# A change to a kernel

A Trainium2 kernel in raw Bass. Each change is traced through the code before it is run; then its result is given, and at the end why.

## The inputs

From the reference program:

~~~python
D_MODEL = 2048
BATCH = 1
SEQ = 256
DEPTH = 1
DEC_BATCH = 8
DEC_SEQ = 1
PAST_LEN = 2048
PAGE_SIZE = 128
HEAD_DIM = 64
ATTN_WIDTH = D_MODEL // 2
N_HEADS = ATTN_WIDTH // HEAD_DIM
N_KV_HEADS = N_HEADS // 4
GROUP = N_HEADS // N_KV_HEADS
Q_DIM = N_HEADS * HEAD_DIM
KV_DIM = N_KV_HEADS * HEAD_DIM
CONV_DIM = D_MODEL - ATTN_WIDTH
CONV_WIDTH = 3
MIX_DIM = Q_DIM + CONV_DIM
IN_DIM = Q_DIM + 2 * KV_DIM + 3 * CONV_DIM
WINDOW = 128
BLOCK = 128
NUM_BUCKETS = 32
MAX_DISTANCE = 128
N_META = 16
D_FF = ((8 * D_MODEL // 3 + 255) // 256) * 256
RMS_EPS = 1e-6
SCALE = HEAD_DIM ** -0.5
kernel_name = "hymba_swa_shortconv_step"
_drawn_inputs = setup_inputs
def setup_inputs(seed: int = 0) -> dict:
    key = jax.random.key(seed)
    ks = jax.random.split(key, 20)
    W_BUF = min(WINDOW, PAST_LEN)
    nrm = jax.random.normal
    return {
        "x_prompt": nrm(ks[0], (BATCH, SEQ, D_MODEL), jnp.float32),
        "x_sample": nrm(ks[1], (DEC_BATCH, DEC_SEQ, D_MODEL), jnp.float32),
        "cache_k": nrm(ks[2], (DEPTH, DEC_BATCH, W_BUF, N_KV_HEADS, HEAD_DIM), jnp.float32),
        "cache_v": nrm(ks[3], (DEPTH, DEC_BATCH, W_BUF, N_KV_HEADS, HEAD_DIM), jnp.float32),
        "state_conv": nrm(ks[4], (DEPTH, DEC_BATCH, CONV_WIDTH - 1, CONV_DIM), jnp.float32),
        "meta_tokens": nrm(ks[5], (N_META, D_MODEL), jnp.float32),
        "rel_bias": 0.5 * nrm(ks[6], (NUM_BUCKETS, N_HEADS), jnp.float32),
        "w_in": nrm(ks[7], (DEPTH, D_MODEL, IN_DIM), jnp.float32) * D_MODEL ** -0.5,
        "conv_w": nrm(ks[8], (DEPTH, CONV_WIDTH, CONV_DIM), jnp.float32) * CONV_WIDTH ** -0.5,
        "attn_sinks": nrm(ks[9], (DEPTH, N_HEADS), jnp.float32),
        "w_out": nrm(ks[10], (DEPTH, MIX_DIM, D_MODEL), jnp.float32) * MIX_DIM ** -0.5,
        "norm_pre_mix": 1.0 + 0.05 * nrm(ks[11], (DEPTH, D_MODEL), jnp.float32),
        "norm_post_mix": 1.0 + 0.05 * nrm(ks[12], (DEPTH, D_MODEL), jnp.float32),
        "norm_pre_ffn": 1.0 + 0.05 * nrm(ks[13], (DEPTH, D_MODEL), jnp.float32),
        "norm_post_ffn": 1.0 + 0.05 * nrm(ks[14], (DEPTH, D_MODEL), jnp.float32),
        "w_gate": nrm(ks[15], (DEPTH, D_MODEL, D_FF), jnp.float32) * D_MODEL ** -0.5,
        "w_up": nrm(ks[16], (DEPTH, D_MODEL, D_FF), jnp.float32) * D_MODEL ** -0.5,
        "w_down": nrm(ks[17], (DEPTH, D_FF, D_MODEL), jnp.float32) * D_FF ** -0.5,
    }
def setup_inputs(seed=0):
    import zlib
    import numpy as np
    out = dict(_drawn_inputs(seed))
    spreads = {}
    factors = {'attn_sinks': 8.0}
    for name, (base, spread) in spreads.items():
        noise = np.random.default_rng([zlib.crc32(name.encode()), seed]).standard_normal(out[name].shape)
        drawn = base * np.exp(spread * noise) if base else spread * noise
        out[name] = __import__('jax').numpy.asarray(drawn.astype(out[name].dtype))
    for name, factor in factors.items():
        out[name] = (out[name] * factor).astype(out[name].dtype)
    return out
~~~

## The kernel

This version passes the check below. Parts that the changes do not touch are left out, as marked.

~~~python
from contextlib import ExitStack
import concourse.bass as bass
from concourse import mybir
F32 = mybir.dt.float32
F32R = mybir.dt.float32r
ALU = mybir.AluOpType
ACT = mybir.ActivationFunctionType
AX = mybir.AxisListType
RADD = bass.bass_isa.ReduceOp.add
P = 128
D = 2048
SEQ = 256
N_META = 16
NP = SEQ + N_META
ND = 8
N = NP + ND
HEAD = 64
HEADS = 16
KVH = 4
GROUP = HEADS // KVH
WINDOW = 128
CONV = 1024
BUCKETS = 32
FF = 5632
IN = 4608
EPS = 1e-6
MASKED = -1e30
T0 = N_META
M = N - T0
U0 = T0 - 2
NU = N - U0
ALL, WANTED = slice(0, N), slice(T0, N)
KEYS_A = T0 + P
OUT_BLOCKS = [(0, P), (P, P), (2 * P, ND)]
KT = D // P
FT = FF // P
CT = CONV // P
RING = 4
NA = 3
NB = 4
ORDER = [4, 5, 6, 0, 1, 2, 3, 7]
NC = len(ORDER)
DC = FT // 2
K_ORDER = [2 * c + j for c in ORDER for j in range(2)]
K_ORDER = [2 * c + j for c in ORDER for j in range(2)]
K_ORDER = [2 * c + j for c in ORDER for j in range(2)]
K_ORDER = [2 * c + j for c in ORDER for j in range(2)]
K_ORDER = [2 * c + j for c in ORDER for j in range(2)]
K_ORDER = [2 * c + j for c in ORDER for j in range(2)]
K_ORDER = [2 * c + j for c in ORDER for j in range(2)]
K_ORDER = [2 * c + j for c in ORDER for j in range(2)]
QKV_TURNS = 2
CONV_TURNS = 4
FF_TURNS = FT // NB
C_QKV = 0
C_CONV = C_QKV + QKV_TURNS * 2 * NC
C_OUT = C_CONV + CONV_TURNS * 2 * NC
C_FF = C_OUT + 4 * NC
C_DOWN = C_FF + FF_TURNS * 2 * NC
C_END = C_DOWN + 4 * DC
BLOCKS = [(0, 128), (128, 128), (256, N - 256)]
V_PRE_MIX, V_POST_MIX, V_PRE_FFN, V_POST_FFN, V_CONV = 0, KT, 2 * KT, 3 * KT, 4 * KT
NVEC = V_CONV + 3 * CT
EXT = SEQ + 2 + 3 * ND
LEAD = 4
X_BANKS = [3, 4, 5, 7]
BIAS_AT, KCT_AT = 10, 18
BIAS_N = 384
def mixer_kernel(nc, x_prompt, x_sample, cache_k, cache_v, state_conv, meta_tokens, rel_bias, w_in,
# ... lines 70 to 73 left out
    with ExitStack() as ctx:
        def sem(name):
            return ctx.enter_context(nc.semaphore(name))
        def place(name, shape, start, dt=F32):
            size = 4
            for s in shape[1:]:
                size *= s
            end = start + -(-size // 32) * 32
            assert end <= nc.sbuf_usable_end, (name, end)
            return nc.alloc_sbuf_tensor_at(name, shape, dt, offset=start), end
        e = -(-nc.sbuf_base // 32) * 32
        ident, e = place("ident", [P, P], e)
        ones, e = place("ones", [P, P], e)
        vec, e = place("vec", [P, NVEC], e)
        rstd, e = place("rstd", [P, N], e)
        eps, e = place("eps", [P, 1], e)
        stat3, e = place("stat3", [P, 8], e)
        resid, operand = place("resid", [P, KT, N], e)
        op_hi, e = place("op_hi", [P, KT, N], operand, F32R)
        op_lo, e = place("op_lo", [P, KT, N], e, F32R)
        raw, e = place("raw", [P, RING, 2, 512], e)
        w_hi, e = place("w_hi", [P, RING, 1024], e, F32R)
        w_lo, area = place("w_lo", [P, RING, 1024], e, F32R)
        h_hi, e = place("h_hi", [P, FT, M], area, F32R)
        h_lo, e = place("h_lo", [P, FT, M], e, F32R)
        gate, e = place("gate", [P, NB, M], e)
        up, keep = place("up", [P, NB, M], e)
        kv_rows, e = place("kv_rows", [P, 4 * P], keep)
        kv_dec, e = place("kv_dec", [ND, 4 * P], e)
        conv_rows, e = place("conv_rows", [2 + ND, CONV], e)
        yT, yT_end = place("yT", [P, KT, M], operand)
        y_sq, e = place("y_sq", [P, NB, M], yT_end)
        y_acc, e = place("y_acc", [P, NB, M], e)
        y_root, e = place("y_root", [P, M], e)
        rows_out, e = place("rows_out", [P, 2, D], area)
        dec_y, e = place("dec_y", [P, KT, ND], e)
        dec_rows_y, e = place("dec_rows_y", [P, P], e)
# ... lines 111 to 132 left out
        rows_in, _ = place("rows_in", [P, 3, D], attn)
# ... lines 134 to 139 left out
        nmax, e = place("nmax", [P, 12], e)
        den, e = place("den", [P, 12], e)
        esk, e = place("esk", [P, 12], e)
        pt, e = place("pt", [P, 3, 512], e)
        pt_m, e = place("pt_m", [N_META, 512], e)
        qd, e = place("qd", [P, 2, ND, 2 * GROUP], e)
        sd, e = place("sd", [P, P + 1], e)
        sd_own8, e = place("sd_own8", [P, ND], e)
        sdt, e = place("sdt", [P, P], e)
        sd_own, e = place("sd_own", [ND, P], e)
        pd, e = place("pd", [P, P], e)
        pd_own, e = place("pd_own", [ND, P], e)
        dstat, e = place("dstat", [P, 8], e)
        sinks_m, e = place("sinks_m", [P, HEADS], e)
        assert e <= keep
        x_sq, _ = place("x_sq", [P, D], area)
        kc, _ = place("kc", [P, ND, 2 * P], conv_area)
        vec_rows, e = place("vec_rows", [NVEC, P], zb_area)
        state_rows, e = place("state_rows", [2 * ND, CONV], e)
        bias_sb, e = place("bias_sb", [HEADS, BIAS_N], e)
        assert e <= after_zb
        mixT, e = place("mixT", [P, KT, M], after_zb)
        sq, e = place("sq", [P, NB, M], max(e, attn))
        acc4, e = place("acc4", [P, NB, M], e)
        root, e = place("root", [P, M], e)
        inv, e = place("inv", [P, M], e)
        tmp, e = place("tmp", [P, 2, 2, M], e)
        assert e <= keep
        x_diag, _ = place("x_diag", [P, 3, P], after_zb)
        ps = ctx.enter_context(nc.psum_tensor("ps", [P, 8, 512], F32))
        raw_landed = [sem(f"raw_landed{s}") for s in range(RING)]
        hi_ready = sem("hi_ready")
        lo_ready = sem("lo_ready")
        chunk_used = sem("chunk_used")
        x_in = [sem(f"x_in{b}") for b in range(3)]
        ident_in, const_in, vec_in, table_in = sem("ident_in"), sem("const_in"), sem("vec_in"), sem("table_in")
        kcache_in, state_in, sink_in, vcache_in = sem("kcache_in"), sem("state_in"), sem("sink_in"), sem("vcache_in")
        filled = sem("filled")
        vec_done, vec_out, table_d_ready = sem("vec_done"), sem("vec_out"), sem("table_d_ready")
        rel_done, rel_out, rel_stored, hankel_in = sem("rel_done"), sem("rel_out"), sem("rel_stored"), sem("hankel_in")
        xt_done, xt_out, x_squared = sem("xt_done"), sem("xt_out"), sem("x_squared")
        op_hi_ready, op_lo_ready = sem("op_hi_ready"), sem("op_lo_ready")
        rms_ready, inv_ready, diag_ready, bcast_done = sem("rms_ready"), sem("inv_ready"), sem("diag_ready"), sem("bcast_done")
        rstd_ready = sem("rstd_ready")
        z_out = sem("z_out")
        bias_done, bias_out = sem("bias_done"), sem("bias_out")
        kct_done, kct_out = sem("kct_done"), sem("kct_out")
        kv_done, kv_out, kd_ready = sem("kv_done"), sem("kv_out"), sem("kd_ready")
        state_done, state_out = sem("state_done"), sem("state_out")
        zeroed, q_staged, k_staged, v_staged, qd_staged = (sem("zeroed"), sem("q_staged"), sem("k_staged"),
# ... lines 190 to 212 left out
        class Own:
            def __init__(self, engine, semaphore):
                self.engine, self.semaphore, self.n, self.turn = engine, semaphore, 0, 0
            def link(self, instruction):
                instruction.then_inc(self.semaphore, 1)
                self.n += 1
                self.engine.wait_ge(self.semaphore, self.n + self.turn)
            def begin(self, turn, per_turn):
                self.turn, self.mark, self.per = turn * per_turn, self.n, per_turn
            def end(self, turns):
                assert self.n - self.mark == self.per, (self.n - self.mark, self.per)
                self.turn, self.n = 0, self.mark + turns * self.per
        def each(ap, shape):
            return ap.unsqueeze(1).broadcast_to(shape)
        def heads4(ap):
            return ap.rearrange("p (h k) -> p h k", h=GROUP)
        def at(ap, i):
            return ap[:, bass.ds(i, 1)].rearrange("p a n -> p (a n)")
        block = ctx.enter_context(nc.Block())
        @block.sync
        def _(sp):
            sp.dma_start(rows_in[N_META:P, 0, :], x_prompt[0, 0:P - N_META, :]).then_inc(x_in[0], 16)
            sp.dma_start(rows_in[0:N_META, 0, :], meta_tokens).then_inc(x_in[0], 16)
            sp.dma_start(rows_in[0:N_META, 2, :], x_prompt[0, SEQ - N_META:SEQ, :]).then_inc(x_in[2], 16)
            sp.dma_start(rows_in[N_META:N_META + ND, 2, :], x_sample[:, 0, :]).then_inc(x_in[2], 16)
            sp.dma_start(rows_in[:, 1, :], x_prompt[0, P - N_META:2 * P - N_META, :]).then_inc(x_in[1], 16)
            def load(n, slot, src, dst, turn=0):
                sp.wait_ge(lo_ready, n + 1 + turn)
                sp.dma_start(dst, src).then_inc(raw_landed[slot], 16)
            def rows_of(w, chunk, col, width):
                return w[chunk * 2 * P:(chunk + 1) * 2 * P, bass.ds(col, width)].rearrange(
                    "(j p) n -> p j n", p=P)
            for c in range(QKV_TURNS * 2 * NC):
                if c == 2 * RING:
                    sp.wait_ge(rel_out, 1)
                    sp.dma_start(bias_rows, bias_sb[:]).then_inc(rel_stored, 16)
                if c == RING + 2:
                    sp.dma_start(state_rows[:], state_conv[0].rearrange("b t c -> (b t) c")).then_inc(state_in, 16)
                if c == 10:
                    sp.wait_ge(rel_stored, 16)
                    sp.wait_ge(xt_done, KT)
                    sp.wait_ge(x_squared, 3)
                    sp.dma_start(hankel[:], bass.AP(bias_rows.tensor, 0, [[1, P], [BIAS_N, HEADS], [1, 2 * P]])).then_inc(hankel_in, 16)
                if c == 12:
                    sp.dma_start(kc[:], cache_k[0].rearrange("b t h d -> t b (h d)")).then_inc(kcache_in, 16)
                if c == 25:
                    sp.dma_start(vc[:], cache_v[0].rearrange("b t h d -> t b (h d)")).then_inc(vcache_in, 16)
                load(C_QKV + c, c % RING, rows_of(w_in[0], ORDER[c % NC], 1152 - 384 * (c // NC), 384),
                     raw[:, c % RING, :, 0:384])
            parts = w_in[0][:, IN - 3 * CONV:IN].rearrange("k (a n) -> k a n", a=3)
            with sp.Fori(0, CONV_TURNS) as turn:
                for c in range(2 * NC):
                    chunk = ORDER[c % NC]
                    sp.wait_ge(lo_ready, C_CONV + c + 1 + turn * (2 * NC))
                    for j in range(2):
                        k = 2 * chunk + j
                        sp.dma_start(raw[:, c % RING, j, 0:384].rearrange("p (a n) -> p a n", a=3),
                                     parts[k * P:k * P + P, :, bass.ds(turn * (2 * P) + c // NC * P, P)]
                                     ).then_inc(raw_landed[c % RING], 16)
            def column(turn, width, k):
                return (turn + turn) * (width // 2) if k == 0 else turn * width
# ... lines 274 to 277 left out
            def ffn_loads(turn):
                for c in range(2 * NC):
                    w = (w_gate, w_up)[c // NC][0]
                    load(C_FF + c, c % RING, rows_of(w, ORDER[c % NC], column(turn, 512, ORDER[c % NC]), 512),
                         raw[:, c % RING], turn * (2 * NC))
# ... lines 283 to 305 left out
            for i in range(8):
                q, t = i // 2, i % 2 * P
                cols = slice(512 * q, 512 * q + 512)
                sp.wait_ge(yt_act, i + 1)
                sp.dma_start(y_prompt[0, t:t + P, cols], rows_out[:, i % 2, cols]).then_inc(stored, 16)
            sp.wait_ge(yt_dve, 1)
            sp.dma_start(y_sample[:, 0, :].rearrange("t (k p) -> k t p", k=KT),
# ... lines 313 to 315 left out
        def _(pe):
            def tr(out, in_):
                n = in_.shape[0]
                return nc.tensor.transpose(out, in_, ident[0:n, 0:n])
            def chunk(slot, tiles, bank, k0, moving_hi, moving_lo, first, last, out, cols):
                for m in range(tiles):
                    for j in range(2):
                        col = (j * tiles + m) * P
                        hi, lo = w_hi[:, slot, col:col + P], w_lo[:, slot, col:col + P]
                        for i, (w, x) in enumerate(((hi, moving_hi), (hi, moving_lo), (lo, moving_hi))):
                            mm = nc.tensor.matmul(ps[:, bank + m, out], w, x[:, k0 + j, cols],
                                                  start=first and j == 0 and i == 0,
                                                  stop=last and j == 1 and i == 2)
                return mm
            def project(n, c, slot, tiles, bank, out, cols, turn=0):
                pe.wait_ge(lo_ready, RING + n + 1 + turn)
                mm = chunk(slot, tiles, bank, 2 * ORDER[c], op_hi, op_lo, c == 0, c == NC - 1, out, cols)
                mm.then_inc(chunk_used, 1)
            def spread(scratch, bank):
                pe.wait_ge(diag_ready, 1)
                nc.tensor.matmul(ps[:, bank, 0:2 * P], ones[:], scratch[:, 0:2, :], start=True, stop=True)
                nc.tensor.matmul(ps[:, bank, 2 * P:N], ones[:], scratch[:, 2, 0:N - 2 * P], start=True, stop=True).then_inc(bcast_done, 1)
            pe.wait_ge(ident_in, 16)
            pe.wait_ge(vec_in, 80)
            tr(ps[:, 7, 0:NVEC], vec_rows[:]).then_inc(vec_done, 1)
            def transpose_x(i):
                k = K_ORDER[i]
                if i >= 4:
                    pe.wait_ge(op_lo_ready, i - 3)
                for blk, (t, size) in enumerate(BLOCKS):
                    if i == 0:
                        pe.wait_ge(x_in[blk], 16 if blk == 1 else 32)
                    mm = tr(ps[:, X_BANKS[i % 4], t:t + size], rows_in[0:size, blk, k * P:k * P + P])
                mm.then_inc(xt_done, 1)
            pe.wait_ge(vec_out, 1)
            for i in range(4):
                transpose_x(i)
            for c in range(QKV_TURNS * 2 * NC):
                if c < NC:
                    pe.wait_ge(op_lo_ready, 2 * c + 2)
                wanted = ALL if c < 2 * NC else WANTED
                project(C_QKV + c, c % NC, c % RING, NA, NA * (c // NC % 2), wanted, wanted)
                for i in range(2 * c + 4, min(2 * c + 6, KT)):
                    transpose_x(i)
                if c == 1:
                    pe.wait_ge(table_in, 32)
                    pe.wait_ge(filled, 4)
# ... lines 363 to 513 left out
            with pe.Fori(0, 2) as turn:
                for c in range(2 * NC):
                    if c < NC:
                        pe.wait_ge(op_lo_ready, KT + (1 if c < 3 else 2 if c < 7 else 3))
                    project(C_OUT + c, c % NC, c % RING, NB, NB * (c // NC), slice(0, M), WANTED, turn * (2 * NC))
            def token_sums(k, total, last, bank):
                pe.wait_ge(acc_ready, k)
                nc.tensor.matmul(ps[:, bank, 0:M], ones[:], total[:, 0, :], start=True, stop=False)
                for m in range(NB):
                    if m % 2 == 0:
                        pe.wait_ge(sq_ready, 5 * (k - 1) + 4 + m // 2)
                    mm = nc.tensor.matmul(ps[:, bank, 0:M], ones[:], last[:, m, :], start=False, stop=m == NB - 1)
                mm.then_inc(sums_done, 1)
# ... lines 527 to 540 left out
            with pe.Fori(0, 2) as turn:
                for c in range(2 * DC):
# ... lines 543 to 550 left out
                    chunk(c % RING, NB, NB * (c // DC), 2 * k, h_hi, h_lo, k == 0, k == DC - 1,
                          slice(0, M), slice(0, M)).then_inc(chunk_used, 1)
            token_sums(2, y_acc, y_sq, 0)
            pe.wait_ge(y_out, 4)
            for i in range(8):
                q, t = i // 2, i % 2 * P
                if i % 2 == 0:
                    pe.wait_ge(y_ready_pool, q + 1)
                    pe.wait_ge(y_ready_dve, q + 1)
                for m in range(NB):
                    mm = tr(ps[:, i, m * P:m * P + P], yT[:, NB * q + m, t:t + P])
                mm.then_inc(yt_done, 1)
            pe.wait_ge(dec_y_ready, 1)
            pe.wait_ge(yt_act, 1)
            tr(ps[:, 0, 0:P], dec_y[:].rearrange("p k t -> p (k t)")).then_inc(yt_done, 1)
        @block.gpsimd
        def _(pool):
            own = Own(pool, pool_own)
            nc.gpsimd.memset(stat3[:, 6:7], 0.0).then_inc(lo_ready, RING)
            nc.gpsimd.memset(cw[:], 0.0).then_inc(chunk_used, RING)
            own.link(nc.gpsimd.memset(eps[:], EPS))
            nc.gpsimd.memset(stat3[:, 7:8], -0.5).then_inc(filled, 1)
            nc.gpsimd.memset(stat3[:, 0:3], 1.0).then_inc(filled, 1)
            pool.wait_ge(filled, 2)
            nc.gpsimd.memset(table[BUCKETS:BUCKETS + 1, :], 1.0).then_inc(filled, 1)
            pool.wait_ge(filled, 3)
            nc.gpsimd.memset(ones[:], 1.0).then_inc(filled, 1)
            pool.wait_ge(filled, 4)
            pool.dma_start(onehot_s[:], onehot).then_inc(table_in, 16)
            pool.dma_start(table[0:BUCKETS, :], rel_bias).then_inc(table_in, 16)
            pool.dma_start(flip[:], squares[1]).then_inc(const_in, 16)
            pool.dma_start(masks[:], row_masks).then_inc(const_in, 16)
            pool.dma_start(sink[:], attn_sinks[0:1, :].broadcast_to([P, HEADS])).then_inc(sink_in, 16)
            pool.wait_ge(rms_ready, 1)
            nc.gpsimd.tensor_tensor(stat3[:, 3:6], stat3[:, 0:3], stat3[:, 7:8].broadcast_to([P, 3]),
                                    ALU.pow).then_inc(inv_ready, 1)
            def stage_k(g):
                nc.gpsimd.tensor_copy(ks[:], at(kd, g)).then_inc(k_staged, 1)
            def stage_v(g):
                for half in range(2):
                    nc.gpsimd.tensor_copy(vs[:, 0:2, half, :], vd[:, 0:2, bass.ds(g * HEAD, HEAD)]).then_inc(v_staged, 1)
                    nc.gpsimd.tensor_copy(vs[0:16, 2, half, :], vd[0:16, 2, bass.ds(g * HEAD, HEAD)]).then_inc(v_staged, 1)
            def tap_of(i):
                return cw[:, i:i + 1].broadcast_to([P, EXT - 2])
            def conv_tile(j, half):
                pool.wait_ge(zb_ready, j + 1)
                g, c, h = (zb[:, half, i, :] for i in range(3))
# ... lines 598 to 611 left out
                nc.gpsimd.tensor_tensor(out[:, 0:SEQ], acc[:, 0:SEQ], g[:, 2:SEQ + 2], ALU.mult)
                nc.gpsimd.tensor_tensor(out[:, SEQ:M], acc[:, SEQ + 2:EXT - 2:3], g[:, SEQ + 2:NU], ALU.mult).then_inc(conv_done, 1)
            CONV_LINKS = 9
            pool.wait_ge(bias_done, HEADS // 2)
# ... lines 616 to 642 left out
            conv_tile(CT - 1, 1)
            def square_sums(k, total, scratch):
                base = 5 * (k - 1)
                pool.wait_ge(sq_ready, base + 2)
                nc.gpsimd.tensor_tensor(total[:], total[:], scratch[:], ALU.add).then_inc(pool_sums, 1)
                pool.wait_ge(pool_sums, 2 * k - 1)
                pool.wait_ge(sq_ready, base + 3)
                nc.gpsimd.tensor_tensor(total[:], total[:], scratch[:], ALU.add).then_inc(pool_sums, 1)
                pool.wait_ge(pool_sums, 2 * k)
                own.link(nc.gpsimd.tensor_tensor(total[:, 0:2, :], total[:, 0:2, :], total[:, 2:4, :], ALU.add))
                nc.gpsimd.tensor_tensor(total[:, 0, :], total[:, 0, :], total[:, 1, :], ALU.add).then_inc(acc_ready, 1)
            square_sums(1, acc4, sq)
            for n in range(NC):
                pool.wait_ge(scaled, n + 1)
                pair = slice(K_ORDER[2 * n], K_ORDER[2 * n] + 2)
                nc.gpsimd.tensor_tensor(resid[:, pair, WANTED], tmp[:, n % 2], resid[:, pair, WANTED], ALU.add).then_inc(resid_ready, 1)
            for i in range(1, 4):
                pool.wait_ge(rsq_ready, 2 * i + 2)
                nc.gpsimd.tensor_tensor(acc4[:], acc4[:], sq[:], ALU.add).then_inc(rsum, 1)
                pool.wait_ge(rsum, i)
            own.link(nc.gpsimd.tensor_tensor(acc4[:, 0:2, :], acc4[:, 0:2, :], acc4[:, 2:4, :], ALU.add))
# ... lines 664 to 676 left out
            for q in range(4):
                pool.wait_ge(y_scaled, 2 * q + 1)
                pair = slice(NB * q, NB * q + 2)
                nc.gpsimd.tensor_tensor(yT[:, pair, :], yT[:, pair, :], resid[:, pair, WANTED], ALU.add).then_inc(y_ready_pool, 1)
        @block.scalar
        def _(act):
            act.dma_start(ident[:], squares[0]).then_inc(ident_in, 16)
            for i, gain in enumerate((norm_pre_mix, norm_post_mix, norm_pre_ffn, norm_post_ffn)):
                act.dma_start(vec_rows[KT * i:KT * i + KT, :], gain[0].rearrange("(t p) -> t p", p=P)).then_inc(vec_in, 16)
            act.dma_start(vec_rows[V_CONV:NVEC, :], conv_w[0].rearrange("i (j p) -> (i j) p", p=P)).then_inc(vec_in, 16)
            def split(n, slot, size, loads, turn=0, turn_loads=0):
                act.wait_ge(raw_landed[slot], 16 * loads + turn_loads)
                act.wait_ge(chunk_used, n + 1 + turn)
                nc.scalar.activation(w_hi[:, slot, 0:size].rearrange("p (j n) -> p j n", j=2),
                                     raw[:, slot, :, 0:size // 2], ACT.Copy).then_inc(hi_ready, 1)
            def loads_to(n):
                a, b = C_CONV // RING, C_OUT // RING
                done = n // RING + 1
                return done + min(max(done - a, 0), b - a)
            def square_x(blk, done):
                size = BLOCKS[blk][1]
                act.wait_ge(x_in[blk], 16 if blk == 1 else 32)
                if done:
                    act.wait_ge(x_squared, done)
                nc.scalar.activation(x_sq[0:size, :], rows_in[0:size, blk, :], ACT.Square,
                                     accum_out=stat3[0:size, blk:blk + 1]).then_inc(x_squared, 1)
            act.wait_ge(filled, 4)
            nc.scalar.activation(stat3[:, 6:7], ones[:, 0:1], ACT.Square)
            square_x(0, 0)
            act.wait_ge(vec_out, 1)
            for n in range(NC):
                for i in (2 * n, 2 * n + 1):
                    k = K_ORDER[i]
                    act.wait_ge(xt_done, i + 1)
                    nc.scalar.activation(op_hi[:, k, :], ps[:, X_BANKS[i % 4], 0:N], ACT.Copy,
                                         scale=vec[:, V_PRE_MIX + k:V_PRE_MIX + k + 1]).then_inc(op_hi_ready, 1)
                    nc.scalar.activation(resid[:, k, :], ps[:, X_BANKS[i % 4], 0:N], ACT.Copy).then_inc(xt_out, 1)
                split(n, n % RING, 768, loads_to(n))
                if n in (2, 5):
                    square_x(*((2, 1) if n == 2 else (1, 2)))
            def stage_q(g):
                for e in range(2):
                    part = slice(HEAD * e, HEAD * e + HEAD)
                    nc.scalar.activation(qs[part, e:GROUP:2, :], zT[part, bass.ds(g * 2, 2), T0:NP], ACT.Copy).then_inc(q_staged, 1)
            for c in range(NC - RING, QKV_TURNS * 2 * NC):
                split(c + RING, c % RING, 768, loads_to(c + RING))
                if KCT_AT <= c < KCT_AT + 4:
                    i = c - KCT_AT
                    act.wait_ge(kct_done, i + 1)
                    nc.scalar.activation(kct[:, 2 * i:2 * i + 2, :, :].rearrange("p b r k -> p (b r k)"),
                                         ps[:, 6 + i % 2, :], ACT.Copy).then_inc(kct_out, 1)
                if c == 23:
                    act.wait_ge(z_out, 2)
                    for a in range(2):
                        for half in range(2):
                            nc.scalar.activation(kd[HEAD * half:HEAD * half + HEAD, a:KVH:2, :],
                                                 zT[HEAD * a:HEAD * a + HEAD, 8:10, 0:NP], ACT.Copy,
                                                 scale=HEAD ** -0.5).then_inc(kd_ready, 1)
# ... lines 735 to 737 left out
            def conv_turn(turn, g, last_turn):
                for c in range(2 * NC):
# ... lines 740 to 752 left out
                    if c in (5, 7):
                        act.wait_ge(probs_t, 4 * turn + (1 if c == 5 else 3))
                        nc.scalar.activation(pt[:, 0 if c == 5 else 1, :], ps[:, 6, :], ACT.Copy).then_inc(probs_t_act, 1)
                    if last_turn and c == 10:
                        act.wait_ge(dec_nmax, 1)
# ... lines 758 to 782 left out
            nc.scalar.activation(op_hi[:, 14:16, WANTED], convT[:, 6:8, :], ACT.Copy).then_inc(op_hi_ready, 1)
            def group_out(k, group, bank, dst, gain, total, scratch, out_ready):
                base = 5 * (k - 1)
                if group == 2:
# ... lines 787 to 789 left out
                if group < 3:
                    square = total if group == 0 else scratch
                    nc.scalar.activation(square[:], ps[:, bank:bank + NB, 0:M], ACT.Square).then_inc(sq_ready, 1)
                else:
                    for m in (0, 2):
                        nc.scalar.activation(scratch[:, m:m + 2, :], ps[:, bank + m:bank + m + 2, 0:M], ACT.Square).then_inc(sq_ready, 1)
                for m in range(NB):
                    t = NB * group + m
# ... lines 798 to 802 left out
            for c in range(4 * NC):
# ... lines 804 to 807 left out
                if c < 4 * NC - 1:
                    split(C_OUT + c + RING, c % RING, 1024, loads_to(C_OUT + c + RING))
            def inverse_rms(k, total, dst):
                nc.scalar.activation(dst, total, ACT.Sqrt, bias=eps[:], scale=1.0 / D).then_inc(root_ready, 1)
            act.wait_ge(sums_done, 1)
            inverse_rms(1, ps[:, 2, 0:M], root[:])
            act.wait_ge(crow_done, 1)
            nc.scalar.activation(conv_rows[:], ps[0:2 + ND, 0:2, :].rearrange("p a n -> p (a n)"), ACT.Copy).then_inc(crow_out, 1)
            def input_pair(n):
                act.wait_ge(resid_ready, n + 1)
                for i in (2 * n, 2 * n + 1):
                    k = K_ORDER[i]
                    nc.scalar.activation(op_hi[:, k, WANTED], resid[:, k, WANTED], ACT.Copy,
                                         scale=vec[:, V_PRE_FFN + k:V_PRE_FFN + k + 1]).then_inc(op_hi_ready, 1)
            def ffn_turn(turn, first):
                for c in range(2 * NC):
# ... lines 824 to 828 left out
                    if first and 2 <= c < 6:
# ... lines 830 to 834 left out
                        for m in range(0, 4, 2):
                            k = K_ORDER[4 * i + m]
                            nc.scalar.activation(square[:, m:m + 2, :], resid[:, k:k + 2, WANTED], ACT.Square).then_inc(rsq_ready, 1)
                    if first and c == NC:
                        act.wait_ge(tot_ready, 1)
# ... lines 840 to 852 left out
            def down_slots(first, count):
                for c in range(first, first + count):
                    split(C_DOWN + c + RING, c % RING, 1024, loads_to(C_DOWN + c + RING))
            def down_turns(first, turns):
                with act.Fori(0, turns) as turn:
                    for c in range(first, first + RING):
                        split(C_DOWN + c + RING, c % RING, 1024, loads_to(C_DOWN + c + RING), turn * RING, turn * 16)
            def down_out(group):
                act.wait_ge(chunk_used, RING + C_DOWN + DC * group + DC)
                group_out(2, group, NB * (group % 2), yT, V_POST_FFN, y_acc, y_sq, y_out)
# ... lines 863 to 880 left out
        def _(dve):
            own = Own(dve, dve_own)
            def split(n, slot, size, turn=0):
                dve.wait_ge(hi_ready, n + 1 + turn)
                hi = w_hi[:, slot, 0:size].rearrange("p (j n) -> p j n", j=2)
                lo = w_lo[:, slot, 0:size].rearrange("p (j n) -> p j n", j=2)
                nc.vector.tensor_tensor(lo, raw[:, slot, :, 0:size // 2], hi.bitcast(F32), ALU.subtract).then_inc(lo_ready, 1)
            def low_half(i, k):
                dve.wait_ge(op_hi_ready, KT + 3 + i + 1)
                nc.vector.scalar_tensor_tensor(out=op_lo[:, k, WANTED], in0=resid[:, k, WANTED],
                                               scalar=vec[:, V_PRE_FFN + k:V_PRE_FFN + k + 1],
                                               in1=op_hi[:, k, WANTED].bitcast(F32), op0=ALU.mult, op1=ALU.subtract).then_inc(op_lo_ready, 1)
            def diagonals(scratch):
                dve.wait_ge(inv_ready, 1)
                nc.vector.tensor_tensor(scratch[:], each(ident[:], [P, 3, P]),
                                        stat3[:, 3:6].unsqueeze(2).broadcast_to([P, 3, P]), ALU.mult).then_inc(diag_ready, 1)
            dve.wait_ge(vec_done, 1)
            nc.vector.tensor_copy(vec[:], ps[:, 7, 0:NVEC]).then_inc(vec_out, 1)
            for n in range(NC):
                for i in (2 * n, 2 * n + 1):
                    k = K_ORDER[i]
                    dve.wait_ge(op_hi_ready, i + 1)
                    dve.wait_ge(xt_out, i + 1)
                    nc.vector.scalar_tensor_tensor(out=op_lo[:, k, :], in0=ps[:, X_BANKS[i % 4], 0:N],
                                                   scalar=vec[:, V_PRE_MIX + k:V_PRE_MIX + k + 1],
                                                   in1=op_hi[:, k, :].bitcast(F32), op0=ALU.mult, op1=ALU.subtract).then_inc(op_lo_ready, 1)
                split(n, n % RING, 768)
                if n == 2:
                    dve.wait_ge(rel_done, 1)
                    nc.vector.tensor_copy(bias_sb[:], ps[0:HEADS, 6, 0:BIAS_N]).then_inc(rel_out, 1)
                    dve.wait_ge(filled, 4)
                    dve.wait_ge(table_in, 32)
                    nc.vector.tensor_copy(table_d[:], each(table[:], [BUCKETS + 1, ND, HEADS])).then_inc(table_d_ready, 1)
                if n == 6:
                    dve.wait_ge(x_squared, 3)
                    nc.vector.tensor_scalar(stat3[:, 0:3], stat3[:, 0:3], 1.0 / D, EPS, ALU.mult, ALU.add).then_inc(rms_ready, 1)
            diagonals(x_diag)
            dve.wait_ge(const_in, 32)
            dve.wait_ge(sink_in, 16)
            own.link(nc.vector.tensor_scalar(nsink[:], sink[:], -1.0, None, ALU.mult))
            for c in range(NC - RING, QKV_TURNS * 2 * NC):
                split(c + RING, c % RING, 768)
                if c == 6:
                    dve.wait_ge(bcast_done, 1)
                    nc.vector.tensor_copy(rstd[:], ps[:, 6, 0:N]).then_inc(rstd_ready, 1)
                    dve.wait_ge(rstd_ready, 1)
                if c % NC == NC - 1:
                    group = c // NC
                    dve.wait_ge(chunk_used, RING + c + 1)
                    bank = NA * (group % 2)
                    wanted = ALL if group < 2 else WANTED
                    size = wanted.stop - wanted.start
                    nc.vector.tensor_tensor(zT[:, 9 - 3 * group:12 - 3 * group, wanted], ps[:, bank:bank + NA, wanted],
                                            each(rstd[:, wanted], [P, NA, size]), ALU.mult).then_inc(z_out, 1)
                if BIAS_AT <= c < BIAS_AT + HEADS // 2:
                    i = c - BIAS_AT
# ... lines 937 to 946 left out
                if c == 23:
                    dve.wait_ge(kv_done, 2)
                    nc.vector.tensor_copy(vd[0:N_META, 2, :], ps[0:N_META, 7, 0:2 * P]).then_inc(kv_out, 1)
                if c == 24:
                    dve.wait_ge(kv_done, 3)
# ... lines 952 to 955 left out
                if c == 27:
                    dve.wait_ge(state_done, 1)
                    nc.vector.tensor_copy(state_t[:].rearrange("p j r -> p (j r)"), ps[:, 6, 0:P]).then_inc(state_out, 1)
            def minus_max(scores, cols, heads):
                own.link(nc.vector.tensor_reduce(nmax[:, cols], scores, AX.X, ALU.max))
                own.link(nc.vector.scalar_tensor_tensor(out=nmax[:, cols], in0=nmax[:, cols], scalar=-1.0, in1=nsink[:, heads],
                                                        op0=ALU.mult, op1=ALU.min))
                nc.vector.tensor_tensor(esk[:, cols], nmax[:, cols], sink[:, heads], ALU.add).then_inc(nmax_ready, 1)
            def normalise(probs, cols):
                own.link(nc.vector.tensor_tensor(den[:, cols], den[:, cols], esk[:, cols], ALU.add))
                own.link(nc.vector.reciprocal(den[:, cols], den[:, cols]))
                nc.vector.tensor_tensor(probs, probs, den[:, cols].unsqueeze(2).broadcast_to(list(probs.shape)),
                                        ALU.mult).then_inc(probs_ready, 1)
            TURN_LINKS = 8
            def conv_turn(turn, g, last_turn):
                heads = bass.ds(g * GROUP, GROUP)
                for c in range(2 * NC):
# ... lines 973 to 979 left out
                    if c == 0:
                        dve.wait_ge(scores_done, 4 * turn + 1)
                        nc.vector.tensor_tensor(s_a[:, :, T0:KEYS_A], heads4(ps[:, 6, :]), bias[:, heads, P:2 * P], ALU.add).then_inc(scores_out, 1)
                        dve.wait_ge(scores_done, 4 * turn + 2)
                        nc.vector.tensor_tensor(s_a[:, :, 0:N_META], heads4(ps[:, 7, 0:GROUP * N_META]),
                                                bias[:, heads, P - N_META:P], ALU.add).then_inc(scores_out, 1)
                        dve.wait_ge(scores_out, 4 * turn + 2)
                        minus_max(s_a[:], slice(0, 4), heads)
                    if c in (1, 2):
                        h = 2 * (c - 1)
                        dve.wait_ge(scores_done, 4 * turn + 2 + c)
                        nc.vector.tensor_tensor(s_b[:, h:h + 2], ps[:, 5 + c, :].rearrange("p (h k) -> p h k", h=2),
                                                bias[:, bass.ds(g * GROUP + h, 2), :], ALU.add).then_inc(scores_out, 1)
                    if c == 2:
                        dve.wait_ge(scores_out, 4 * turn + 4)
# ... lines 995 to 1005 left out
                    if c == 6:
                        dve.wait_ge(probs_t, 4 * turn + 2)
                        nc.vector.tensor_copy(pt_m[:], ps[0:N_META, 7, :]).then_inc(probs_t_dve, 1)
                    if c == 8:
                        dve.wait_ge(probs_t, 4 * turn + 4)
                        nc.vector.tensor_copy(pt[:, 2, :], ps[:, 7, :]).then_inc(probs_t_dve, 1)
                    if last_turn and c == 9:
# ... lines 1013 to 1015 left out
                        own.link(nc.vector.tensor_reduce(dstat[:, 5:6], sd_own8[:], AX.X, ALU.add))
                        nc.vector.tensor_tensor(sd[:, P:P + 1], sd[:, P:P + 1], dstat[:, 5:6], ALU.add).then_inc(dec_rows_out, 1)
                        dve.wait_ge(dec_rows_out, 2)
                        own.link(nc.vector.tensor_reduce(dstat[:, 0:1], sd[:], AX.X, ALU.max))
# ... lines 1020 to 1052 left out
            def invert(k, src, dst):
                dve.wait_ge(root_ready, k)
                nc.vector.reciprocal(dst, src).then_inc(rms_inverse, 1)
                dve.wait_ge(rms_inverse, k)
            invert(1, root[:], inv[:])
            dve.wait_ge(mix_out, 4)
            def scale_pair(n):
                if n < NC:
                    k = K_ORDER[2 * n]
                    if n >= 2:
                        dve.wait_ge(resid_ready, n - 1)
                    nc.vector.tensor_tensor(tmp[:, n % 2], mixT[:, k:k + 2, :], each(inv[:], [P, 2, M]), ALU.mult).then_inc(scaled, 1)
            def low_pair(n):
                for i in (2 * n, 2 * n + 1):
                    low_half(i, K_ORDER[i])
            def scale_out(dst, bank, ready, c, turn):
                dve.wait_ge(chunk_used, RING + C_FF + c + 1 + turn * (2 * NC))
                nc.vector.tensor_tensor(dst[:], ps[:, bank:bank + NB, 0:M], each(rstd[:, 0:M], [P, NB, M]), ALU.mult).then_inc(ready, 1)
# ... lines 1071 to 1101 left out
            for q in range(4):
# ... lines 1103 to 1105 left out
                dve.wait_ge(y_scaled, 2 * q + 2)
                nc.vector.tensor_tensor(yT[:, pair, :], yT[:, pair, :], resid[:, pair, WANTED], ALU.add).then_inc(y_ready_dve, 1)
            dve.wait_ge(y_ready_pool, 4)
            dve.wait_ge(y_ready_dve, 4)
            nc.vector.tensor_copy(dec_y[:], yT[:, :, SEQ:M]).then_inc(dec_y_ready, 1)
            dve.wait_ge(yt_done, 9)
            nc.vector.tensor_copy(dec_rows_y[:], ps[:, 0, 0:P]).then_inc(yt_dve, 1)
# ... lines 1113 to 1131 left out
def kernel(x_prompt, x_sample, cache_k, cache_v, state_conv, meta_tokens, rel_bias, w_in, conv_w,
# ... lines 1133 to 1150 left out
    for name, value in inputs.items():
        arrays[f"in_{name}"] = np.ascontiguousarray(value)
        args[name] = nc.dram_tensor(f"in_{name}", arrays[f"in_{name}"].shape, F32, kind="ExternalInput").ap()
    for name, shape in outputs.items():
        args[name] = nc.dram_tensor(f"out_{name}", shape, F32, kind="ExternalOutput").ap()
    args["bias_rows"] = nc.dram_tensor("bias_rows", (HEADS, BIAS_N), F32, kind="Internal").ap()
# ... lines 1157 to 1160 left out
~~~

## The check

Each version is built for the chip and then run in the instruction-level simulator with its race detector on. The run must end, and the outputs must be finite and agree with the reference within bounds. A version can fail by a data race, a semaphore race, a deadlock, NaN or inf, wrong values, a read of memory that it has not written, or a refusal by the build. The simulator fills memory that was never written with NaN and refuses most reads of bytes that still belong to an earlier tile.

## Change 1, to the kernel above

~~~diff
--- before.py
+++ after.py
@@ -87,6 +87,7 @@
         vec, e = place("vec", [P, NVEC], e)
         rstd, e = place("rstd", [P, N], e)
         eps, e = place("eps", [P, 1], e)
+        stat_b, e = place("stat_b", [P, 4], e)
         stat3, e = place("stat3", [P, 8], e)
         resid, operand = place("resid", [P, KT, N], e)
         op_hi, e = place("op_hi", [P, KT, N], operand, F32R)
@@ -152,7 +153,7 @@
         dstat, e = place("dstat", [P, 8], e)
         sinks_m, e = place("sinks_m", [P, HEADS], e)
         assert e <= keep
-        x_sq, _ = place("x_sq", [P, D], area)
+        x_sq, _ = place("x_sq", [P, D // 2], area)
         kc, _ = place("kc", [P, ND, 2 * P], conv_area)
         vec_rows, e = place("vec_rows", [NVEC, P], zb_area)
         state_rows, e = place("state_rows", [2 * ND, CONV], e)
@@ -171,7 +172,7 @@
         hi_ready = sem("hi_ready")
         lo_ready = sem("lo_ready")
         chunk_used = sem("chunk_used")
-        x_in = [sem(f"x_in{b}") for b in range(3)]
+        x_in = [[sem(f"x_in{half}_{b}") for b in range(3)] for half in range(2)]
         ident_in, const_in, vec_in, table_in = sem("ident_in"), sem("const_in"), sem("vec_in"), sem("table_in")
         kcache_in, state_in, sink_in, vcache_in = sem("kcache_in"), sem("state_in"), sem("sink_in"), sem("vcache_in")
         filled = sem("filled")
@@ -231,11 +232,15 @@
         block = ctx.enter_context(nc.Block())
         @block.sync
         def _(sp):
-            sp.dma_start(rows_in[N_META:P, 0, :], x_prompt[0, 0:P - N_META, :]).then_inc(x_in[0], 16)
-            sp.dma_start(rows_in[0:N_META, 0, :], meta_tokens).then_inc(x_in[0], 16)
-            sp.dma_start(rows_in[0:N_META, 2, :], x_prompt[0, SEQ - N_META:SEQ, :]).then_inc(x_in[2], 16)
-            sp.dma_start(rows_in[N_META:N_META + ND, 2, :], x_sample[:, 0, :]).then_inc(x_in[2], 16)
-            sp.dma_start(rows_in[:, 1, :], x_prompt[0, P - N_META:2 * P - N_META, :]).then_inc(x_in[1], 16)
+            def load_x(half):
+                cols = slice(half * D // 2, (half + 1) * D // 2)
+                done = x_in[half]
+                sp.dma_start(rows_in[N_META:P, 0, cols], x_prompt[0, 0:P - N_META, cols]).then_inc(done[0], 16)
+                sp.dma_start(rows_in[0:N_META, 0, cols], meta_tokens[:, cols]).then_inc(done[0], 16)
+                sp.dma_start(rows_in[:, 1, cols], x_prompt[0, P - N_META:2 * P - N_META, cols]).then_inc(done[1], 16)
+                sp.dma_start(rows_in[0:N_META, 2, cols], x_prompt[0, SEQ - N_META:SEQ, cols]).then_inc(done[2], 16)
+                sp.dma_start(rows_in[N_META:N_META + ND, 2, cols], x_sample[:, 0, cols]).then_inc(done[2], 16)
+            load_x(1)
             def load(n, slot, src, dst, turn=0):
                 sp.wait_ge(lo_ready, n + 1 + turn)
                 sp.dma_start(dst, src).then_inc(raw_landed[slot], 16)
@@ -243,6 +248,8 @@
                 return w[chunk * 2 * P:(chunk + 1) * 2 * P, bass.ds(col, width)].rearrange(
                     "(j p) n -> p j n", p=P)
             for c in range(QKV_TURNS * 2 * NC):
+                if c == 2:
+                    load_x(0)
                 if c == 2 * RING:
                     sp.wait_ge(rel_out, 1)
                     sp.dma_start(bias_rows, bias_sb[:]).then_inc(rel_stored, 16)
@@ -251,7 +258,7 @@
                 if c == 10:
                     sp.wait_ge(rel_stored, 16)
                     sp.wait_ge(xt_done, KT)
-                    sp.wait_ge(x_squared, 3)
+                    sp.wait_ge(x_squared, 6)
                     sp.dma_start(hankel[:], bass.AP(bias_rows.tensor, 0, [[1, P], [BIAS_N, HEADS], [1, 2 * P]])).then_inc(hankel_in, 16)
                 if c == 12:
                     sp.dma_start(kc[:], cache_k[0].rearrange("b t h d -> t b (h d)")).then_inc(kcache_in, 16)
@@ -343,8 +350,9 @@
                 if i >= 4:
                     pe.wait_ge(op_lo_ready, i - 3)
                 for blk, (t, size) in enumerate(BLOCKS):
-                    if i == 0:
-                        pe.wait_ge(x_in[blk], 16 if blk == 1 else 32)
+                    half = k * P // (D // 2)
+                    if i == 0 or half == 0 and K_ORDER[i - 1] * P >= D // 2:
+                        pe.wait_ge(x_in[half][blk], 16 if blk == 1 else 32)
                     mm = tr(ps[:, X_BANKS[i % 4], t:t + size], rows_in[0:size, blk, k * P:k * P + P])
                 mm.then_inc(xt_done, 1)
             pe.wait_ge(vec_out, 1)
@@ -571,6 +579,7 @@
             own.link(nc.gpsimd.memset(eps[:], EPS))
             nc.gpsimd.memset(stat3[:, 7:8], -0.5).then_inc(filled, 1)
             nc.gpsimd.memset(stat3[:, 0:3], 1.0).then_inc(filled, 1)
+            nc.gpsimd.memset(stat_b[:], 0.0)
             pool.wait_ge(filled, 2)
             nc.gpsimd.memset(table[BUCKETS:BUCKETS + 1, :], 1.0).then_inc(filled, 1)
             pool.wait_ge(filled, 3)
@@ -693,16 +702,17 @@
                 a, b = C_CONV // RING, C_OUT // RING
                 done = n // RING + 1
                 return done + min(max(done - a, 0), b - a)
-            def square_x(blk, done):
+            def square_x(half, blk, done):
                 size = BLOCKS[blk][1]
-                act.wait_ge(x_in[blk], 16 if blk == 1 else 32)
+                act.wait_ge(x_in[half][blk], 16 if blk == 1 else 32)
                 if done:
                     act.wait_ge(x_squared, done)
-                nc.scalar.activation(x_sq[0:size, :], rows_in[0:size, blk, :], ACT.Square,
-                                     accum_out=stat3[0:size, blk:blk + 1]).then_inc(x_squared, 1)
+                total = (stat3, stat_b)[half]
+                nc.scalar.activation(x_sq[0:size, :], rows_in[0:size, blk, half * D // 2:(half + 1) * D // 2], ACT.Square,
+                                     accum_out=total[0:size, blk:blk + 1]).then_inc(x_squared, 1)
             act.wait_ge(filled, 4)
             nc.scalar.activation(stat3[:, 6:7], ones[:, 0:1], ACT.Square)
-            square_x(0, 0)
+            square_x(1, 0, 0)
             act.wait_ge(vec_out, 1)
             for n in range(NC):
                 for i in (2 * n, 2 * n + 1):
@@ -712,8 +722,8 @@
                                          scale=vec[:, V_PRE_MIX + k:V_PRE_MIX + k + 1]).then_inc(op_hi_ready, 1)
                     nc.scalar.activation(resid[:, k, :], ps[:, X_BANKS[i % 4], 0:N], ACT.Copy).then_inc(xt_out, 1)
                 split(n, n % RING, 768, loads_to(n))
-                if n in (2, 5):
-                    square_x(*((2, 1) if n == 2 else (1, 2)))
+                if 2 <= n < 7:
+                    square_x(*((1, 1), (1, 2), (0, 0), (0, 1), (0, 2))[n - 2], n - 1)
             def stage_q(g):
                 for e in range(2):
                     part = slice(HEAD * e, HEAD * e + HEAD)
@@ -912,7 +922,8 @@
                     dve.wait_ge(table_in, 32)
                     nc.vector.tensor_copy(table_d[:], each(table[:], [BUCKETS + 1, ND, HEADS])).then_inc(table_d_ready, 1)
                 if n == 6:
-                    dve.wait_ge(x_squared, 3)
+                    dve.wait_ge(x_squared, 6)
+                    own.link(nc.vector.tensor_tensor(stat3[:, 0:3], stat3[:, 0:3], stat_b[:, 0:3], ALU.add))
                     nc.vector.tensor_scalar(stat3[:, 0:3], stat3[:, 0:3], 1.0 / D, EPS, ALU.mult, ALU.add).then_inc(rms_ready, 1)
             diagonals(x_diag)
             dve.wait_ge(const_in, 32)
~~~

### Trace

1. The diff, hunk by hunk.
- `place`: new SBUF tensor `stat_b` [128, 4] fp32, 32 bytes per partition after rounding; everything placed later moves by 32 bytes.
- `x_sq` shrinks to [128, 1024].
- `x_in` becomes six semaphores, `x_in[half][blk]`.
- SP: the five x loads become `load_x(half)` over 1024 columns; `load_x(1)` is issued first.
- SP: `load_x(0)` is issued at `c == 2`.
- SP: the `hankel` load waits on `x_squared` 6, not 3.
- PE: `transpose_x` waits on `x_in[half][blk]` at two values of `i`.
- Pool: new `memset(stat_b[:], 0.0)` with no increment.
- ACT: `square_x` takes `half` and accumulates into `stat3` or `stat_b`; the first call is `(1, 0, 0)`.
- ACT: five more squares, at n = 2..6.
- DVE: waits on `x_squared` 6, adds `stat_b[:, 0:3]` into `stat3[:, 0:3]` through `own.link`.

2. DMA counts. Per half, block 0 takes two DMAs (32), block 1 one (16), block 2 two (32). The waits `16 if blk == 1 else 32` are the full totals of each semaphore, so a partial count from a sibling DMA cannot meet them. Source and destination use the same `cols`: 0:1024 and 1024:2048. These counts agree.

3. PE waits. `ORDER = [4,5,6,0,1,2,3,7]` gives `K_ORDER` = 8, 9, 10, 11, 12, 13, 0, 1, 2, 3, 4, 5, 6, 7, 14, 15.
- i = 0: k = 8, half = 1024 // 1024 = 1; waits on all three `x_in[1]`.
- i = 1..5: half 1, covered by those waits.
- i = 6: k = 0, half 0, `K_ORDER[5] * P` = 1664 >= 1024; waits on all three `x_in[0]`.
- i = 7: half 0, previous k = 0, no wait; i = 6 covers it, and likewise up to i = 13.
- i = 14, 15: k = 14, 15, half 1, covered at i = 0.
Every transpose reads landed columns.

4. Can the later `load_x(0)` close a cycle? Pool's first memset gives `lo_ready` RING = 4. `load(n)` waits for `lo_ready >= n + 1`, so c = 0..3 pass on that gift alone. `load_x(0)` stands before `load` at c = 2 and depends on no PE, ACT or DVE progress beyond it. PE first needs half 0 at `transpose_x(6)`, reached at c = 1 (`range(6, 8)`). No cycle here.

5. ACT squares. The star applies to the indexed tuple, so the calls are: before the loop (1,0,0); n = 2 (1,1,1); n = 3 (1,2,2); n = 4 (0,0,3); n = 5 (0,1,4); n = 6 (0,2,5). All six pairs occur once and `x_squared` ends at 6. Each call with `done` > 0 waits for the previous square's completion, which orders the repeated writes to `x_sq`. Shapes: `x_sq[0:size, :]` is 1024 wide, as is the input slice. Each call waits on its own `x_in[half][blk]`.

6. Waits on `x_squared >= 6` and deadlock. DVE waits at n = 6. The sixth square follows ACT's `split(6)` and the copies for i = 12, 13.
- `split(6)` needs `raw_landed[2] >= 32` (SP load 6 needs `lo_ready >= 7`, DVE split 2) and `chunk_used >= 7` (4 plus three projects, c = 0..2).
- `xt_done >= 14`: `transpose_x(13)` is at PE c = 4, needing `op_lo_ready >= 10` (DVE n = 4) and `lo_ready >= 9` for `project(4)` (DVE split 4).
All are DVE steps before n = 6. SP waits at c = 10, after loads 0..9, and load 6 is behind it by then. Neither wait blocks its own producer.

7. Does the `hankel` load still follow the last read of `rows_in` and the last write to `x_sq`? The placement of `hankel` is left out (lines 111 to 139). The printed waits are `xt_done >= KT` and `x_squared >= 6`, the final values of both, so all transposes and all six squares are complete. Both halves of the x loads have landed, since those readers waited for them. `x_sq` occupies a subset of its former bytes.

8. Who writes `stat_b` before it is read, and what orders the writes? Writers: Pool's memset over all 128 × 4 elements, and ACT's `accum_out` for half 1. The printed Pool sequence is:
- `memset(stat3[:, 7:8])` → `filled` 1, `memset(stat3[:, 0:3])` → `filled` 2
- `memset(stat_b[:], 0.0)`, no `then_inc`
- `pool.wait_ge(filled, 2)`, `memset(table...)` → 3
- `pool.wait_ge(filled, 3)`, `memset(ones)` → 4
ACT does `act.wait_ge(filled, 4)`, one activation, then `square_x(1, 0, 0)` writes `stat_b[0:128, 0:1]`. The question: does `filled >= 4` imply that the `stat_b` memset has completed? The wait for 2 is met by the two `stat3` memsets, both issued before it, so it says nothing of `stat_b`. The claim would have to rest on a later Pool instruction's completion.

9. Testing that claim. The Trainium skill, "PSUM — Partial Sum Buffer", states that the GpSimd queue is strict FIFO. The Trainium skill, "GPSIMD Engine Reference", states that an instruction completes only when read-done and write-done hold on all eight cores, that idle cores also take part, that write-done means data landed in SBUF, and that each core starts the next instruction when it finishes its share of the previous one. Its warning is that consecutive Pool instructions are no barrier between cores: a Pool reader of another core's partitions can be early. That case is not this one: the consumer is ACT, waiting on the completion increment of `memset(ones[:])`, which covers all 128 partitions and stands two instructions later on every core. Each core has finished its 16 partitions of `stat_b` before its share of `ones`, and the increment to 4 needs all eight. So `filled >= 4` follows the memset. The margin is thinner than for `stat3[:, 0:3]`, whose memset carries its own increment.

10. DVE's read of `stat_b[:, 0:3]`. Column 2, rows 24..127, is written only by the memset, since block 2 has 280 − 256 = 24 rows. The chain is memset, `filled` 4, ACT squares, `x_squared` 6, DVE add. Those rows give 1.0 + 0.0, finite, so the later `pow` by −0.5 sees what it saw before. For real rows, the earlier code accumulated over a 1.0 fill in `stat3`; whether `accum_out` overwrites or adds, half 0 behaves as before and half 1 starts from 0.0, so the sum is the full sum of squares as previously.

11. The new DVE instruction. Both inputs are fp32 SBUF from partition 0, the same quadrant; shapes [128, 3]. `own.link` increments `dve_own` to 1 and waits for 1 before `tensor_scalar` reads `stat3`, which closes the same-engine read after write. It precedes any `begin`, so `n` shifts every later threshold by one consistently, and `end`'s per-turn assert is untouched. The instruction before it, `split(6)`, writes `w_lo`, which is unrelated.

12. Resources. Space grows by 32 bytes; the placements behind `attn`, `conv_area` and `zb_area` are left out, so no total can be formed. Offsets stay multiples of 32. Three more semaphores are added; part of the list is left out.

13. Weighing. Counts, shapes and cycles close in steps 2 to 7 and 11. The riskiest new access is ACT's `accum_out` into `stat_b[0:128, 0:1]` against the memset without an increment; it is closed by `act.wait_ge(filled, 4)` on the later full-width `ones` memset. A data race there is the main alternative, the space limit a small second. The forecast is a pass.

Verdict before the run: it passes the check (chance of passing: 66 in 100).

### Result

The version failed with a data race.

~~~text
RaceCondition: Serialization hazard (Pool instruction with Q7 core 2 writing SBUF partitions 32-47 then Pool instruction with Q7 core 0 writing SBUF partitions 32-47): the earlier instruction is Pool instruction #10 and engine Pool is only synchronized with Pool instructions through #9 when the current instruction issues; two Q7 cores both reading, or both writing, the same 16 SBUF partitions at the same time can corrupt data and hang the Pool engine (seen on trn2 hardware). Make the Pool engine wait for the earlier instruction's completion before it issues the current one.
Earlier instruction:
I-4983 :  PL Memset out=[dt.float32@stat_b_54_set:[[4, 128], [1, 4]]] mode=Const constant=0 
Current instruction:
I-4985 :  PL Memset wait:S[filled]>=2 out=[dt.float32@table_94_set+512:[[16, 1], [1, 16]]] mode=Const constant=1065353216  update:S[filled]++1
~~~

## Trying a fix

I-4983, the earlier one (Pool #10), is the change's memset of `stat_b`: 128 partitions from 0, so partitions 32-47 are Q7 core 2's. I-4985 is `table[BUCKETS:BUCKETS + 1, :]`: it starts at partition 32, so core 0 writes there. The bytes differ, but two cores write the same 16 partitions. I-4985 waits for `filled` 2, which the two `stat3` memsets supply, so Pool is synchronized only through #9. The change's `memset(stat_b[:], 0.0)` follows them without an increment. Step 9 considered only ACT as consumer and left this Pool pair open. Pool must wait for the `stat_b` memset before I-4985. `own.link` supplies that and leaves the many printed waits on `filled` 4 alone. The other printed start-up memsets before `table` are covered by existing waits.

~~~diff
--- before.py
+++ after.py
@@ -580,5 +580,5 @@
             nc.gpsimd.memset(stat3[:, 7:8], -0.5).then_inc(filled, 1)
             nc.gpsimd.memset(stat3[:, 0:3], 1.0).then_inc(filled, 1)
-            nc.gpsimd.memset(stat_b[:], 0.0)
+            own.link(nc.gpsimd.memset(stat_b[:], 0.0))
             pool.wait_ge(filled, 2)
             nc.gpsimd.memset(table[BUCKETS:BUCKETS + 1, :], 1.0).then_inc(filled, 1)
~~~

Pool now waits on `pool_own` for the `stat_b` memset before it issues the `table` memset, so cores 2 and 0 no longer overlap, and ACT's `filled` 4 follows it too. The new risk is one more count in `pool_own`: `Own` carries it into later thresholds, and only a left-out literal wait could break. No space is added. A second fault behind the first is possible, but steps 2 to 7 and 11 hold on recount. Chance of passing: 90 in 100.

The patched version passed the check.

The run confirms that the linked `stat_b` memset ends the reported hazard, and that the shifted `pool_own` count breaks nothing the check exercises; the patched version was not run on a chip. This cures the fault: Pool really waits for the memset. It gives up the overlap of that memset with the `table` fill, which was the hazard itself, and no part of the change. The printed code shows no further place to mend.

## Why change 1 failed

The deciding rule comes from the message: two different Q7 cores must not both write, or both read, the same 16 partitions at once, whatever the tensors. Before the change, `pool.wait_ge(filled, 2)` covered the last full-width memset before the `table` fill. The Trainium skill, "GPSIMD Engine Reference", says consecutive Pool instructions are no barrier between cores. The message states that such a pair can corrupt data and hang the Pool engine, as seen on trn2 hardware.

The trace in hindsight. Step 8 listed `memset(stat_b[:], 0.0)` next to `memset(table...)` and noted that the wait for 2 "says nothing of `stat_b`", then asked only whether ACT was safe. Step 9 dismissed the no-barrier warning with "That case is not this one: the consumer is ACT". That answer holds for ACT, but it does not settle the memset against the next Pool instruction: step 9 took the warning only as one about a Pool reader and did not ask which partitions each core takes in the `table` fill. Cores are counted from the operand's start partition, so the same 16 partitions can fall to different cores in two instructions. The neighbour was never tested: `table[BUCKETS:BUCKETS + 1, :]` does not start at partition 0, unlike the full-width fills.

The passing code fenced exactly that instruction with `pool.wait_ge(filled, 2)` before and `pool.wait_ge(filled, 3)` after, though it shares no bytes with `stat3` or `ones`. The new memset stands in front of the first of those waits, which does not count it. Step 13 thus named the right instruction with the wrong partner. The patched version keeps the memset where it stood and adds the missing wait. The semaphore counts of steps 2 to 7 recount correctly.

To carry over. When a Pool instruction is added, compare it with the Pool instructions around it, counting the cores from each operand's start partition. Where two different cores would both write, or both read, the same 16 partitions, Pool must wait, by an existing wait, a new one or an explicit drain, for the earlier instruction's completion before it issues the later one, even when the tensors differ.
